# A change to a kernel

A Trainium2 kernel in raw Bass. Each change is traced through the code before it is run; then its result is given, and at the end why.

## The inputs

From the reference program:

~~~python
D_MODEL = 1024
BATCH = 1
SEQ = 512
DEPTH = 1
HEAD_DIM = 128
HEADS_PER_GROUP = 4
DILATION_GROUPS = ((128, 1), (512, 4), (2048, 16))
N_GROUPS = 3
ATT_WIDTH = HEADS_PER_GROUP * HEAD_DIM
QKV_WIDTH = N_GROUPS * ATT_WIDTH
BAND_BLOCK = 128
LRU_WIDTH = D_MODEL
LRU_BLOCKS = 16
LRU_BLOCK_DIM = LRU_WIDTH // LRU_BLOCKS
CONV_WIDTH = 4
LRU_C = 8.0
N_BRANCHES = 2
NORM_EPS = 1e-6
NEG_INF = -1e30
SPLIT_SIZES = (QKV_WIDTH, QKV_WIDTH, QKV_WIDTH, ATT_WIDTH, LRU_WIDTH, LRU_WIDTH, N_BRANCHES * D_MODEL)
IN_WIDTH = 3 * QKV_WIDTH + ATT_WIDTH + 2 * LRU_WIDTH + N_BRANCHES * D_MODEL
DEPTH_2 = 2
HEAD_DIM_2 = 64
GM_GROUPS = 4
GM_CHUNK = 128
GM_WIDTH = GM_GROUPS * HEAD_DIM_2
DA_HEADS = 4
DA_QK_DIM = HEAD_DIM_2 // 2
DA_V_DIM = HEAD_DIM_2
DA_QK_WIDTH = DA_HEADS * 2 * DA_QK_DIM
DA_WIDTH = DA_HEADS * DA_V_DIM
NSA_HEADS = 8
NSA_KV_GROUPS = 2
NSA_WIDTH = NSA_HEADS * HEAD_DIM_2
NSA_KV_WIDTH = NSA_KV_GROUPS * HEAD_DIM_2
CMP_LEN = 32
CMP_STRIDE = 16
SLC_LEN = 64
def setup_inputs(seed=0):
    out = dict(first_inputs(seed))
    for name, value in second_inputs(seed + 1).items():
        if name != "x":
            out[name + "_2"] = value
    return out
def setup_inputs(seed=0):
    import zlib
    import numpy as np
    out = dict(_drawn_inputs(seed))
    spreads = {}
    factors = {'b_mod': 4.075,
     'g_pre': 3.17,
     'conv_b': 6.705,
     'b_rg': 64.0,
     'b_ig': 52.069,
     'g_post': 3.913,
     'gm_ln_g_2': 8.0,
     'gm_b_s_2': 2.962,
     'da_lambda_2': 8.0,
     'da_sub_g_2': 6.299,
     'nsa_cmp_pe_2': 48.731}
    for name, (base, spread) in spreads.items():
        noise = np.random.default_rng([zlib.crc32(name.encode()), seed]).standard_normal(out[name].shape)
        drawn = base * np.exp(spread * noise) if base else spread * noise
        out[name] = __import__('jax').numpy.asarray(drawn.astype(out[name].dtype))
    for name, factor in factors.items():
        out[name] = (out[name] * factor).astype(out[name].dtype)
    return out
~~~

## The kernel

This version passes the check below. Parts that the changes do not touch are left out, as marked.

~~~python
import math
import numpy as np
import concourse.bass as bass
from concourse import mybir
F32 = mybir.dt.float32
F32R = mybir.dt.float32r
ALU = mybir.AluOpType
ACT = mybir.ActivationFunctionType
AX = mybir.AxisListType.X
NEG = -1.0e30
BIG = 3.0e38
EPS = 1e-6
S = 512
D = 1024
NK = 8
FULL, H0, H1 = slice(0, 512), slice(0, 256), slice(256, 512)
def host_constants():
# ... lines 18 to 21 left out
    c["ones"] = np.ones((128, 128), np.float32)
# ... lines 23 to 39 left out
    end = np.arange(32) * 16 + 31
    ok = (end[None, None, :] <= q[:, :, None]) & (np.arange(32) < 31)[None, None, :]
# ... lines 42 to 60 left out
    l2 = np.concatenate([co, si, *table(64, end)], 1)
# ... lines 62 to 65 left out
RES = ["ident", "ones", "bones", "tril", "C", "R64", "ca", "any", "quad"]
# ... lines 67 to 72 left out
    def up(self, key, by=1):
        self.n += by
        self.new[key] = self.n
        return self.sem, by
# ... lines 77 to 84 left out
    def up(self, key, lets=None):
        if lets is not None:
            self.let[lets] = (self.name, key)
        return super().up(key)
    def wait_ge(self, sig, key):
        v = sig.value(key)
        if v > self.seen.get(sig.name, 0):
            self.e.wait_ge(sig.sem, v)
            self.seen[sig.name] = v
# ... lines 94 to 100 left out
        before, self.held[i], self.at[key] = self.held[i], key, i
# ... lines 102 to 110 left out
    def add(name, w, c0, n, k0=0, nk=NK, kind="split"):
# ... lines 112 to 216 left out
def build(nc, A, out, old):
# ... lines 218 to 245 left out
    ident, ones = cst["ident"], cst["ones"]
    tmp = [sb(f"tmp{i}", 512) for i in range(5)]
    vec, small, rstd, nacc = sb("vec", 480), sb("small", 512), sb("rstd", 512), sb("nacc", 512)
# ... lines 249 to 254 left out
    sq7 = tmp[4]
# ... lines 256 to 286 left out
    rs2 = mg[0]
# ... lines 288 to 403 left out
    def dve_w(name, ahead=1, last=1):
        for i, h in due("dve", name, ahead, last):
            dve.wait_ge(w_hi, (i, h))
            o, r = half(w_los[place_of[i]], i, h)
            nc.vector.tensor_tensor(o, r, half(w_his[place_of[i]], i, h)[0].bitcast(F32), ALU.subtract).then_inc(
                *w_lo.up((i, h)))
# ... lines 410 to 462 left out
                    hook(i, k)
    def natural_block(name, key, t, u, tb):
        sl = slice(tb * 128, tb * 128 + 128)
        n = units[name][2]
        for k in range(NK):
            w1, w2 = u(k)
            nc.tensor.matmul(t[:, 0:n], h_lo[:, k, sl], w1, start=k == 0, stop=False)
            nc.tensor.matmul(t[:, 0:n], h_hi[:, k, sl], w2, start=False, stop=False)
            m = nc.tensor.matmul(t[:, 0:n], h_hi[:, k, sl], w1, start=False, stop=k == NK - 1)
        m.then_inc(*pe.up(key))
        unit_end[name, 0] = unit_end[name, 1] = key
    def ended(name):
        return unit_end[name, halves(index[name]) - 1]
    def turn(o, i):
        n = i.shape[0]
        return nc.tensor.transpose(o, i, ident[0:n, 0:n])
    H, AA = (h_hi, h_lo), (a_hi, a_lo)
    plan = ada_plan()
    ada = [(st, j) + job for st in ("b", ("f", 0, 0), ("f", 0, 1), ("f", 1, 0)) for j, job in enumerate(plan[st])]
    ada_no = {(st, j): n for n, (st, j, *_) in enumerate(ada)}
    ada_end = {st: ada_no[st, len(plan[st]) - 1] if plan[st] else None for st in plan}
    side_in = [sig(f"side{i}_in") for i in range(3)]
    swa = [sb(f"swa{i}", 2048, at=phase1 + 8192 * i) for i in range(3)]
    swb = [sb(f"swb{i}", 1024, at=at_a + 4096 + 16384 * i) for i in range(2)]
    swf = [sb(f"swf{i}", 2048, at=at_swf + 8192 * i) for i in range(3)]
    acc4 = [nacc[:, 0:256], nacc[:, 256:512], rstd[:, 0:256], rstd[:, 256:512]]
    acc4f = [nacc[:, 0:256], nacc[:, 256:512], tmp[4][:, 0:256], tmp[4][:, 256:512]]
    def ada_slot(n):
        st, j = ada[n][:2]
        if st == "b":
            return (j % 3, swa[j % 3]) if j < 8 else (j % 2, swb[j % 2])
        return j % 3, swf[j % 3]
    def ada_acc(n):
        st, j, _, _, wd, _ = ada[n]
        return (acc4 if st == "b" else acc4f)[j % 4][:, 0:wd]
    def sp_ada(n):
        st, j, w, c0, wd, _ = ada[n]
        i, t = ada_slot(n)
        same = [m for m in range(n) if ada_slot(m)[0] == i]
        if same:
            sp.wait_ge(dve, ("acc", same[-1]))
        nc.sync.dma_start(view(t, NK, wd), wview(w, c0, wd, 0, NK)).then_inc(*side_in[i].up(n, 16))
    def dve_ada(n):
        st, j, w, c0, wd, m = ada[n]
        i, t = ada_slot(n)
        v, acc = view(t, NK, wd), ada_acc(n)
        cv = csil[:, 8:16] if m else csil[:, 0:8]
        dve.wait_ge(side_in[i], n)
        if j >= 4:
            dve.wait_ge(pe, ("ada", n - 4))
        nc.vector.tensor_scalar(acc, v[:, 0, :], cv[:, 0:1], None, ALU.mult).then_inc(*dve.up(("acc0", n)))
        for k in range(1, NK):
            dve.wait_ge(dve, PREV)
            nc.vector.scalar_tensor_tensor(acc, v[:, k, :], cv[:, k:k + 1], acc, ALU.mult, ALU.add).then_inc(
                *dve.up(("acc", n) if k == NK - 1 else ("acc", n, k)))
    def pe_ada(n, ring):
        wd = ada[n][4]
        t = bank(("ada", n), ring)
        pe.wait_ge(dve, ("acc", n))
        for i in range(0, wd, 128):
            m = turn(t[:, i:i + 128], ada_acc(n)[:, i:i + 128])
        m.then_inc(*pe.up(("ada", n)))
    def dve_mod(n):
        st, j, w, c0, wd, m = ada[n]
        q, k = c0 // 128, wd // 128
        d = mod[m][:, q:q + k]
        dve.wait_ge(pe, ("ada", n))
        nc.vector.tensor_reduce(d, ps.of(("ada", n))[:, 0:wd].rearrange("p (m n) -> p m n", m=k), AX, ALU.add).then_inc(
            *dve.up(("mod0", n), lets=("ada", n)))
        dve.wait_ge(dve, PREV)
        bias = V(f"b_ada{m - 1}" if m else "b_mod")
        nc.vector.tensor_tensor(d, d, bias[:, q:q + k], ALU.add).then_inc(*dve.up(("mod", n)))
    COLS = (H0, H1, FULL)
    def act_square(st, c, hv, by):
        o = nacc if c == 0 else sq7 if c == NK - 1 else tmp[(c - 1) % 3]
        act.wait_ge(dve, by)
        if 0 < c < NK - 1 and c > 3:
            act.wait_ge(dve, ("na", st, c - 3, 2))
        src = outin if st == "b2" else x
        nc.scalar.activation(o[:, COLS[hv]], src[:, c, COLS[hv]], ACT.Square).then_inc(*act.up(("sq", st, c, hv)))
# ... lines 543 to 556 stand in the diff
            nc.scalar.preload_act_table_set("natural_log_exp_and_others")
            tables[0] = "ln_exp"
    def act_rstd(st, hv, key, lets, rstd=rstd):
        cols = COLS[hv]
        act.wait_ge(pe, key)
        ln_exp()
        nc.scalar.activation(rstd[:, cols], ps.of(lets)[:, cols], ACT.Ln, scale=1.0 / D, bias=eps_c).then_inc(
            *act.up(("ln", st, hv), lets=lets))
        act.wait_ge(act, PREV)
        nc.scalar.activation(rstd[:, cols], rstd[:, cols], ACT.Exp, scale=-0.5).then_inc(*act.up(("rstd", st, hv)))
    def act_modulate(st, hv, add, h_free, between=None):
        cols = COLS[hv]
        for c in range(NK):
            y = tmp[c % 4][:, cols]
            if c == 0 and h_free is not None:
                act.wait_ge(pe, h_free)
            act.wait_ge(dve, ("y", st, hv, c))
            nc.scalar.activation(h_hi[:, c, cols], y, ACT.Identity, bias=add[:, c:c + 1]).then_inc(*act.up(("hh", st, hv, c)))
            for f in (between or {}).get(c, ()):
                f()
    def dve_modulate(st, hv, mul, add, between=None, rstd=rstd):
        cols = COLS[hv]
        def low(c):
            dve.wait_ge(act, ("hh", st, hv, c))
            nc.vector.scalar_tensor_tensor(h_lo[:, c, cols], tmp[c % 4][:, cols], add[:, c:c + 1],
                                           h_hi[:, c, cols].bitcast(F32), ALU.add, ALU.subtract).then_inc(
                                               *dve.up(("h", st, hv, c)))
        for c in range(NK):
            if c == 0:
                dve.wait_ge(act, ("rstd", st, hv))
            if c >= 4:
                dve.wait_ge(dve, ("h", st, hv, c - 4))
            elif hv == 1:
                dve.wait_ge(dve, ("h", st, 0, c + 4))
            nc.vector.scalar_tensor_tensor(tmp[c % 4][:, cols], x[:, c, cols], mul[:, c:c + 1], rstd[:, cols], ALU.mult,
                                           ALU.mult).then_inc(*dve.up(("y", st, hv, c)))
            if c:
                low(c - 1)
            for f in (between or {}).get(c, ()):
                f()
        low(NK - 1)
    def act_split(key, c, src, by):
        act.wait_ge(dve, by)
        nc.scalar.activation(a_hi[:, c, :], src, ACT.Copy).then_inc(*act.up(("ah",) + key))
    def dve_split(key, c, src):
        dve.wait_ge(act, ("ah",) + key)
        nc.vector.tensor_tensor(a_lo[:, c, :], src, a_hi[:, c, :].bitcast(F32), ALU.subtract).then_inc(*dve.up(("a",) + key))
    TAIL = (4, 5, 6, 7)
    def pe_tail(st, nxt, blocks, nk, rows):
        for hv in range(2):
            for c, (name, u, c0) in zip(TAIL, blocks):
                key = ("t", st, c, hv)
                dense(name, [(key, bank(key, F_DENSE))], u, c0, AA, nk, rows=rows, cols=COLS[hv])
                if (c, hv) == (4, 1):
                    if nxt == "end":
                        pe_columns(0)
                    else:
                        pe_sums(nxt, 0)
                if (c, hv) == (6, 1) and nxt == "end":
                    for hf in range(2):
                        pe_finish(0, hf)
    def dve_xup(st, key, c, hv, gain):
        dve.wait_ge(pe, key)
        nc.vector.scalar_tensor_tensor(x[:, c, COLS[hv]], ps.of(key)[:, COLS[hv]], gain[:, c:c + 1], x[:, c, COLS[hv]],
                                       ALU.mult, ALU.add).then_inc(*dve.up(("x",) + key, lets=key))
    def first_of(st):
        return [("dq", st[1]), ("dk", st[1])] if st[0] == "m" else [("g", st, 0), ("u", st, 0)]
    def act_tail(st, nxt):
        ln_exp()
        for c in TAIL:
            act_square(nxt, c, 0, ("x", "t", st, c, 0))
            if c < 6 and nxt != "end":
                act_w(first_of(nxt)[0], 0, c - 4)
    def dve_tail(st, nxt, gain):
        for c in TAIL:
            dve_xup(st, ("t", st, c, 0), c, 0, gain)
            if c > 4:
# ... lines 634 to 639 stand in the diff
    def dve_second(st, b4, gain):
# ... lines 641 to 647 stand in the diff
    ssq, rs4, half_b, lam4 = small[:, 280:284], small[:, 284:288], small[:, 384:400], small[:, 240:248]
    def load_vectors(queue, g):
        r0 = 0
        for name, ap, n in groups[g]:
            if name.startswith("sub_g"):
                for hh in range(2):
                    queue.dma_start(vs[g][r0:r0 + 1, hh * 64:hh * 64 + 64], ap).then_inc(*ld_v[g].up(g, 16))
            else:
                queue.dma_start(vs[g][r0:r0 + n, 0:128], ap).then_inc(*ld_v[g].up(g, 16))
            r0 += n
    def sp_start():
        nc.sync.dma_start(res[:, 0:256], A["k_res"][:, 0:256]).then_inc(*ld_res[0].up(0, 16))
        for tb in range(4):
            nc.sync.dma_start(xs[tb][:, :], A["x"][0, tb * 128:tb * 128 + 128, :]).then_inc(*ld_x[tb].up(0, 16))
        for q in range(4):
            for a in range(2):
                nc.sync.dma_start(mw[q][:, :, a * 256:a * 256 + 256],
                                  wview(("w_mod", 0), a * 1024 + q * 256, 256, 0, NK)).then_inc(*ld_mw[q][a].up(0, 16))
            if q < 2:
                sp_raw(q)
            if q == 1:
                load_vectors(nc.sync, 1)
        sp_raw(2)
        sp.wait_ge(pool, "wg0")
        for t_, n in ((wrg, "w_rg"), (wig, "w_ig")):
            for par in range(2):
                d = t_[par * 64:par * 64 + 64, :].rearrange("p (c j) -> p c j", c=8)[:, :, par * 64:par * 64 + 64]
                nc.sync.dma_start(d, A[n][0].rearrange("(c t) i j -> t i c j", t=2)[par]).then_inc(*ld_wg.up(0, 16))
        nc.sync.dma_start(res[:, 256:], A["k_res"][:, 256:]).then_inc(*ld_res[1].up(0, 16))
        for g in range(2, len(groups)):
            load_vectors(nc.sync, g)
    def pe_vectors(g):
        n = vspan[g][1] - vspan[g][0]
        t = bank(("vec", g), (6,) if g < 2 else B_AUX)
        pe.wait_ge(ld_v[g], g)
        turn(t[:, 0:n], vs[g][0:n, 0:128]).then_inc(*pe.up(("vec", g)))
    def dve_vectors(g):
        a, b = vspan[g]
        dve.wait_ge(pe, ("vec", g))
        nc.vector.tensor_copy(vec[:, a:b], ps.of(("vec", g))[:, 0:b - a]).then_inc(*dve.up(("vec", g), lets=("vec", g)))
    def pe_start():
        pe.wait_ge(ld_res[0], 0)
        for tb in range(4):
            for hf in range(2):
                t = bank(("xt", tb, hf), B_DENSE)
                pe.wait_ge(ld_x[tb], 0)
                for c in range(4):
                    m = turn(t[:, c * 128:c * 128 + 128], xs[tb][:, (hf * 4 + c) * 128:(hf * 4 + c) * 128 + 128])
                m.then_inc(*pe.up(("xt", tb, hf)))
            if tb == 0:
                pe_vectors(0)
    def pe_rstd():
        t = bank(("nrm", "b1"), (7,))
        pe.wait_ge(dve, "diag")
        nc.tensor.matmul(t[:, :], ones, nacc[:, :], start=True, stop=True).then_inc(*pe.up(("nrm", "b1")))
    def pe_rows(q):
        t = bank(("mt", q), (4, 5))
        for a in range(2):
            pe.wait_ge(ld_mw[q][a], 0)
        pe.wait_ge(pool, "cb")
        for k in range(PRESUM[q], NK):
            nc.tensor.matmul(t[:, :], cb[k][:, :], mw[q][:, k, :], start=k == PRESUM[q], stop=False)
    def pe_presum(q):
        pe.wait_ge(dve, ("msum", q))
        nc.tensor.matmul(ps.of(("mt", q))[:, :], ones, msum[q][:, :], start=False, stop=True).then_inc(*pe.up(("mt", q)))
    def pe_norm(st, hv, cs):
        t = bank(("nrm", st, hv), F_AUX) if cs[0] == 0 else ps.of(("nrm", st, hv))
        for c in cs:
            pe.wait_ge(act, ("sqp", st, hv, c))
            nc.tensor.matmul(t[:, COLS[hv]], ones, tmp[c % 4][:, COLS[hv]], start=c == 0, stop=c == NK - 1).then_inc(
                *pe.up(("nrm", st, hv, c)))
    def act_norm(st, hv, c):
        act.wait_ge(dve, ("xo", hv, c))
        if c >= 4:
            act.wait_ge(pe, ("nrm", st, hv, c - 4))
        nc.scalar.activation(tmp[c % 4][:, COLS[hv]], x[:, c, COLS[hv]], ACT.Square).then_inc(*act.up(("sqp", st, hv, c)))
    def act_start():
        load_vectors(nc.scalar, 0)
        for tb in range(4):
            if tb == 2:
# ... lines 728 to 763 left out
    def dve_start():
# ... lines 765 to 774 left out
        for tb in range(4):
            nc.vector.tensor_scalar(nacc[:, tb * 128:tb * 128 + 128], ident, rs4[:, tb:tb + 1], None, ALU.mult).then_inc(
# ... lines 777 to 781 left out
        dve_w(("U", 0), 0)
        dve_low(0)
        dve_presum(1)
        dve_w(("U", 1), 0)
# ... lines 786 to 813 left out
    def dve_xn(q):
        dve.wait_ge(pe, ("nrm", "b1"))
        dve.wait_ge(dve, ("xt", 3, 1))
        for c in (2 * q, 2 * q + 1):
            nc.vector.tensor_tensor(xn[c][:, :], x[:, c, :], ps.of(("nrm", "b1"))[:, :], ALU.mult).then_inc(
                *dve.up(("xn", c), lets=("nrm", "b1") if c == NK - 1 else None))
    def dve_shift_scale(q):
# ... lines 821 to 824 left out
        for n in range(4):
            nc.vector.tensor_tensor_reduce(nacc[:, n * 128:n * 128 + 128], ps.of(("mt", q))[:, n * 128:n * 128 + 128], ident,
# ... lines 827 to 839 left out
    def pool_start():
# ... lines 841 to 846 left out
        for k in range(min(PRESUM), NK):
            v.tensor_scalar(cb[k][:, :], ones, csil[:, k:k + 1], None, ALU.mult).then_inc(
# ... lines 849 to 868 left out
        then(v.tensor_scalar(lam4, w3, -4.0, None, ALU.mult), "end")
# ... lines 870 to 917 left out
    def act_root(p):
        for c in (2 * p, 2 * p + 1):
            act.wait_ge(dve, ("om", c))
            nc.scalar.activation(tmp[c % 2 * 2][:, :], tmp[c % 2 * 2][:, :], use(ACT.Sqrt), scale=0.25).then_inc(
                *act.up(("sq", c)))
# ... lines 923 to 937 left out
    def dve_gates_of(p):
        for c in (2 * p, 2 * p + 1):
            l_, i_ = la[c % 4][:, :], ii[c % 4][:, :]
            dve.wait_ge(act, ("r", c))
            dve.wait_ge(pool, ("lam", "end"))
# ... lines 943 to 954 left out
    def dve_scan(p):
        for c in (2 * p, 2 * p + 1):
            i_, th = ii[c % 4][:, :], tmp[c % 2 * 2][:, :]
            dve.wait_ge(act, ("sq", c))
# ... lines 959 to 1048 left out
    def act_recurrent():
# ... lines 1050 to 1059 left out
        for p in (1, 2):
            nxt = ("L", p + 1) if p == 1 else ("Mb", 0)
# ... lines 1062 to 1066 left out
            act_w(nxt, 0, 0)
            act_gates_of(p)
            act_w(nxt, 0)
# ... lines 1070 to 1085 left out
    def dve_recurrent():
        dve_w(("L", 0), 0)
        dve_conv(0)
        dve_conv(1)
        dve_w(("U", 2), 0)
# ... lines 1091 to 1094 left out
        dve_w(("L", 1), 0, 0)
        dve_gates_of(0)
        dve_w(("L", 1), 0)
        dve_decay(0)
        for p in (1, 2):
            nxt = ("L", p + 1) if p == 1 else ("Mb", 0)
            dve_conv(2 * p + 2)
            dve_w(("U", 3) if p == 1 else ("L", 3), 0)
            dve_conv(2 * p + 3)
            dve_scan(p - 1)
            dve_w(nxt, 0, 0)
            dve_gates_of(p)
            dve_w(nxt, 0)
            dve_decay(p)
        dve_scan(2)
        dve_w(("Mb", 1), 0)
        dve_gates_of(3)
        dve_decay(3)
        dve_w(("pb", 0), 0, 0)
        dve_scan(3)
        dve_w(("pb", 0), 0)
        for s, name in enumerate(B_UNITS):
# ... lines 1117 to 1119 left out
            dve_w(name)
# ... lines 1121 to 1178 left out
        before = None
# ... lines 1180 to 1274 left out
        before = None
# ... lines 1276 to 1371 left out
    def dve_attention():
        att = None
        for s, name, j, done in att_sequence():
# ... lines 1375 to 1377 left out
            for m in range(4 if name[0] == "pa" else 2):
# ... lines 1379 to 1383 left out
                if m == 0:
                    dve_w(name, 1, 0 if name[0] == "G" else 1)
# ... lines 1386 to 1410 left out
                if m == 0 and name[0] == "G":
                    dve_att_end(done)
                    dve_w(name)
# ... lines 1414 to 1420 left out
    def pe_out():
        us = {}
        for hv in range(2):
            for q in range(4):
                if hv == 0:
                    us[q] = unit(("wo", q))
                if (hv, q) == (0, 0):
                    dense(("wo", q), [(("wo", c, hv), bank(("wo", c, hv), W_DENSE)) for c in range(2)], us[q], 0, H, NK,
                          lambda k: pe.wait_ge(dve, ("h", "wo", 0, k)), cols=COLS[hv])
                    continue
                for m in range(2):
                    key = ("wo", q * 2 + m, hv)
                    dense(("wo", q), [(key, bank(key, W_DENSE))], us[q], m * 128, H, NK, cols=COLS[hv])
                    if key == ("wo", 0, 1):
                        pe_sums("b2", 0)
                    elif key == ("wo", 2, 1):
                        pe_norm(("f", 0, 0), 0, (0, 1, 2, 3))
                    elif key == ("wo", 4, 1):
                        pe_norm(("f", 0, 0), 0, (4, 5, 6, 7))
    def act_wo(c, hv):
        cols = COLS[hv]
        o = nacc if c == 0 else sq7 if c == NK - 1 else tmp[(c - 1) % 3]
        act.wait_ge(pe, ("wo", c, hv))
        act.wait_ge(dve, "gp")
        act.wait_ge(dve, ("h", "wo", 0, c))
        nc.scalar.activation(outin[:, c, cols], ps.of(("wo", c, hv))[:, cols], ACT.Copy, scale=gp[:, c:c + 1]).then_inc(
            *act.up(("z", c, hv)))
        if 3 < c < NK - 1:
            act.wait_ge(dve, ("na", "b2", c - 3, hv))
        nc.scalar.activation(o[:, cols], ps.of(("wo", c, hv))[:, cols], ACT.Square).then_inc(
            *act.up(("sq", "b2", c, hv), lets=("wo", c, hv)))
    def act_out():
        for c in range(NK):
            act.wait_ge(dve, ("pa", c))
            if c == 0:
                act.wait_ge(pe, ended(("Ma", 3)))
            nc.scalar.activation(h_hi[:, c, :], outin[:, c, :], ACT.Copy).then_inc(*act.up(("hh", "wo", 0, c)))
        for c in range(NK):
            if c in (0, 2, 4):
                act_w(("wo", c // 2))
            act_wo(c, 0)
        st = ("f", 0, 0)
        ln_exp()
        act_wo(0, 1)
        act_rstd("b2", 0, ("nrm", "b2", 0), ("nrm", "b2", 0))
        for c in range(NK):
            act_norm(st, 0, c)
            if c == 1:
                act_wo(1, 1)
            elif c == 3:
                act_w(("wo", 3), 1, 0)
                act_wo(2, 1)
            elif c == 5:
                act_wo(3, 1)
        act_w(("wo", 3))
        act_wo(4, 1)
    def dve_wo_split(c):
        dve.wait_ge(act, ("hh", "wo", 0, c))
        nc.vector.tensor_tensor(h_lo[:, c, :], outin[:, c, :], h_hi[:, c, :].bitcast(F32), ALU.subtract).then_inc(
            *dve.up(("h", "wo", 0, c)))
    def dve_x(hv, between):
        cols = COLS[hv]
        def add(c):
            dve.wait_ge(dve, ("on", hv, c))
            nc.vector.tensor_tensor(x[:, c, cols], x[:, c, cols], outin[:, c, cols], ALU.add).then_inc(
                *dve.up(("xo", hv, c)))
        dve.wait_ge(act, ("rstd", "b2", hv))
        for c in range(NK):
            dve.wait_ge(act, ("z", c, hv))
            nc.vector.tensor_tensor(outin[:, c, cols], outin[:, c, cols], rstd[:, cols], ALU.mult).then_inc(
                *dve.up(("on", hv, c)))
            if c:
                add(c - 1)
            for f in between.get(c, ()):
                f()
        add(NK - 1)
    def dve_out():
        nc.vector.tensor_tensor(gp, mod[0][:, 16:24], V("g_post"), ALU.mult).then_inc(*dve.up("gp"))
        for c in range(4, NK):
            dve_wo_split(c)
# ... lines 1501 to 1507 stand in the diff
        dve_w(("wo", 3), 1, 0)
        dve_nacc("b2", 3, 1)
        dve_w(("wo", 3))
    def sp_out():
        for q in range(4):
            sp_raw(index["wo", q] + 2)
    def pe_first(st, units_, ring):
        us = [(name, unit(name), [(key, bank(key, ring)) for key in keys]) for name, keys in units_]
        for hv in range(2):
            for name, u, fills in us:
                def hook(j):
                    if hv or before(st) is None and name == us[0][0] and j != 3:
                        return
                    if before(st) is None and name == us[0][0]:
                        pe_sums("b2", 1)
                    elif before(st) is None and j in (1, 3, 5):
                        pe_norm(st, 1, {1: (0, 1), 3: (2, 3, 4), 5: (5, 6, 7)}[j])
                    elif before(st) is not None and name == us[0][0] and j == 4:
                        pe_sums(st, 1)
                dense(name, fills if hv else [(None, t) for _, t in fills], u, 0, H, NK,
                      lambda k: pe.wait_ge(dve, ("h", st, hv, k)), cols=COLS[hv], hook=hook)
    def act_to_h(st, add, h_free, b4, first):
        if b4 is None:
            act_rstd(st, 0, ("nrm", st, 0, 7), ("nrm", st, 0), rs2)
            act_modulate(st, 0, add, h_free, {1: [lambda: act_wo(5, 1)], 2: [lambda: act_w(first[1], 0, 0)],
                                              4: [lambda: act_wo(6, 1)], 5: [lambda: act_w(first[1], 0)],
                                              7: [lambda: act_wo(7, 1)]})
            return
        act_rstd(st, 0, ("nrm", st, 0), ("nrm", st, 0))
        act_square(st, 4, 1, ("x", "t", b4, 4, 1))
        second = act_second(st, b4)
        second[2] = [lambda: act_w(first[1], 0, 0)]
        second[4] = [lambda: act_w(first[1], 0)]
        act_modulate(st, 0, add, h_free, second)
    def act_to_h2(st, add, b4):
        if b4 is None:
            act_rstd("b2", 1, ("nrm", "b2", 1), ("nrm", "b2", 1))
            for c in range(NK):
                act_norm(st, 1, c)
            act_rstd(st, 1, ("nrm", st, 1, 7), ("nrm", st, 1), rs2)
        else:
            act_rstd(st, 1, ("nrm", st, 1), ("nrm", st, 1))
        act_modulate(st, 1, add, None)
# ... lines 1551 to 1557 stand in the diff
            dve_w(first_of(st)[1], 0)
    def before(st):
        return {("f", 0, 0): None, ("m", 0): ("f", 0, 0), ("f", 0, 1): ("m", 0), ("f", 1, 0): ("f", 0, 1),
                ("m", 1): ("f", 1, 0), ("f", 1, 1): ("m", 1), "end": ("f", 1, 1)}[st]
    def after(st):
        return {("f", 0, 0): ("m", 0), ("m", 0): ("f", 0, 1), ("f", 0, 1): ("f", 1, 0), ("f", 1, 0): ("m", 1),
                ("m", 1): ("f", 1, 1), ("f", 1, 1): "end"}[st]
    def ffn_units(st):
        n = 0
        for g, (f0, nf) in enumerate(GROUPS):
            for f in range(f0, f0 + nf, 2):
                yield n, ("g", st, f)
                yield n + 1, ("u", st, f)
                n += 2
            for q in range(4):
                yield n, ("d", st, g, q)
                n += 1
    def pe_ffn(st):
        first = ada_no.get((st, 0), 0)
        for n, name in ffn_units(st):
            if name[0] != "d":
                f = name[2]
                if n == 0:
                    pe_first(st, [((kind, st, 0), [(kind, st, 0), (kind, st, 1)]) for kind in "gu"], F_DENSE)
                elif n > 1:
                    u = unit(name)
                    for m in range(2):
                        key = (name[0], st, f + m)
                        dense(name, [(key, bank(key, F_DENSE))], u, m * 128, H, NK)
            else:
                _, _, g, q = name
                nf = GROUPS[g][1]
                if g == 2 and q == 2:
                    us = [("d", st, g, q_) for q_ in (2, 2, 3, 3)]
                    us = [(n_, unit(n_)) for n_ in us]
                    pe_tail(st, after(st), [(n_, u, i % 2 * 128) for i, (n_, u) in enumerate(us)], nf, range(nf))
                elif q == 0:
                    dense(name, [(("d", st, g, c), bank(("d", st, g, c), F_DENSE)) for c in range(2)], unit(name), 0, AA, nf,
                          lambda k: pe.wait_ge(dve, ("a", st, GROUPS[g][0] + k)))
                elif (g, q) != (2, 3):
                    u = unit(name)
                    for m in range(2):
                        key = ("d", st, g, q * 2 + m)
                        dense(name, [(key, bank(key, F_DENSE))], u, m * 128, AA, nf)
            if 0 <= n - 2 < len(plan[st]):
                pe_ada(first + n - 2, F_AUX)
    def act_ffn(st):
        _, l, i = st
        md = mod[1 + l]
        add = md[:, 48 * i:48 * i + 8]
        b4 = before(st)
        block2[0] = True
        h_free = ("wo", 7, 0) if b4 is None else ("gu", b4[1], 1) if b4[0] == "m" else ("u", b4, 21)
        act_to_h(st, add, h_free, b4, [("g", st, 0), ("u", st, 0)])
        for n, name in ffn_units(st):
            if n == 0:
                act_to_h2(st, add, b4)
                act_w(("u", st, 0), 1, 0)
            elif name[2:] != (2, 3):
                act_w(name)
            if name[0] == "g":
                for f in (name[2], name[2] + 1):
                    act.wait_ge(pe, ("g", st, f))
                    if f >= 4:
                        act.wait_ge(dve, ("a", st, f - 4))
                    nc.scalar.activation(tmp[f % 4][:, :], ps.of(("g", st, f))[:, :], use(ACT.Silu)).then_inc(
                        *act.up(("silu", st, f), lets=("g", st, f)))
            elif name[0] == "u":
                for f in (name[2], name[2] + 1):
                    g = min(f // 8, 2)
                    if g:
                        act.wait_ge(pe, ("d", st, g - 1, 7))
                    act_split((st, f), f - GROUPS[g][0], tmp[f % 4][:, :], ("mul", st, f))
            elif name[2] == 2:
                q = name[3]
                if q == 0 and plan[st]:
                    act.wait_ge(pe, ("ada", ada_end[st]))
                if q < 2:
                    for c in (2 * q, 2 * q + 1):
                        act_square(after(st), c, 2, ("x", "d", st, 2, c))
# ... lines 1638 to 1647 left out
    def dve_ffn(st):
# ... lines 1649 to 1651 left out
        add = md[:, k * 8:k * 8 + 8]
# ... lines 1653 to 1657 left out
        for n, name in ffn_units(st):
            if n == 0:
                if b4 is None:
                    dve_x(1, {})
                dve_modulate(st, 1, mu, add, None, rs2 if b4 is None else rstd)
            if name[2:] != (2, 3):
                dve_w(name)
# ... lines 1665 to 1674 left out
            elif name[0] == "d":
# ... lines 1676 to 1678 left out
                elif (g, q) != (2, 3):
                    for c in (2 * q, 2 * q + 1):
                        dve_xup(st, ("d", st, g, c), c, 2, hg)
                        if g == 2 and c > 1:
                            dve_nacc(after(st), c - 1, 2)
                    if g == 2 and q == 1:
                        dve_nacc(after(st), 3, 2)
# ... lines 1686 to 1749 left out
    def pe_da(l):
        od = [None]
        def step(s):
# ... lines 1753 to 1784 left out
            if s in (12, 20):
# ... lines 1786 to 1788 left out
                nc.tensor.matmul(t[:, :], cst["bones"], nacc[:, :], start=True, stop=True).then_inc(*pe.up(("db", l, c)))
# ... lines 1790 to 1804 left out
    def dve_da(l):
# ... lines 1806 to 1821 left out
        for s in range(22):
# ... lines 1823 to 1841 left out
            if s in (17, 21):
# ... lines 1843 to 1845 left out
                nc.vector.scalar_tensor_tensor(nacc[:, :], o, lv[:, 7:8], rstd[:, :], ALU.mult, ALU.mult).then_inc(
                    *dve.up(("dx", l, c)))
                dve_split((("m", l), 2 + c), 2 + c, nacc[:, :])
            yield
    def act_da(l):
# ... lines 1851 to 1856 left out
        for s in range(22):
# ... lines 1858 to 1872 left out
            if s in (11, 19):
# ... lines 1874 to 1880 left out
                nc.scalar.activation(nacc[:, :], o, ACT.Square).then_inc(*act.up(("dsq", l, c)))
# ... lines 1882 to 1888 left out
            if s in (17, 21):
                c = s // 21
                act_split((("m", l), 2 + c), 2 + c, nacc[:, :], ("dx", l, c))
# ... lines 1892 to 1929 left out
    def act_hidden_silu(l, m):
# ... lines 1931 to 1934 left out
        nc.scalar.activation(z, z, use(ACT.Ln), bias=ones[0:64, 0:1]).then_inc(*act.up(("h4", l, m)))
# ... lines 1936 to 2057 left out
    def pe_nsa(l):
# ... lines 2059 to 2111 left out
        def bias_rows():
            t = bank(("bs", l), N_TR)
            pe.wait_ge(ld_bs, l)
            for g in range(4):
                m = nc.tensor.matmul(t[g % 2 * 64:g % 2 * 64 + 64, g // 2 * 128:g // 2 * 128 + 128], ones[0:1, 0:64],
# ... lines 2117 to 2311 left out
        st = ("m", l)
        pe_first(st, [((n, l), [(n, l, 0), (n, l, 1)]) for n in ("dq", "dk")], M_FIRST)
# ... lines 2314 to 2411 left out
    def act_mixer(l):
        st, b4 = ("m", l), ("f", l, 0)
        add = mod[1 + l][:, 24:32]
# ... lines 2415 to 2496 left out
        nxt = after(st)
        for c in range(4):
            act_square(nxt, c, 2, ("x", "o2", l, c))
        act_tail(st, nxt)
    def dve_mixer(l):
        st, b4 = ("m", l), ("f", l, 0)
        md = mod[1 + l]
        add, gain = md[:, 24:32], md[:, 40:48]
# ... lines 2505 to 2521 left out
        dve_w(("xa", l))
        dve_rope(l, 0)
        dve_rope(l, 1)
        dve_w(("dv", l))
# ... lines 2526 to 2535 left out
        dve_w(("nq", l, 0), 2, 0)
        steps(1)
        dve_rope(l, 4)
        dve_w(("nq", l, 0), 2)
# ... lines 2540 to 2542 left out
        dve_w(("nq", l, 1), 2, 0)
        steps(1)
        dve_rope(l, 6)
        dve_w(("nq", l, 1), 2)
# ... lines 2547 to 2556 left out
        dve_w(("kk", l), 2, 0)
        steps(1)
        dve_rope(l, 8)
        dve_w(("kk", l), 2)
# ... lines 2561 to 2565 left out
        dve_w(("vv", l), 2)
# ... lines 2567 to 2572 left out
        for name in (("gv", l), ("gu", l)):
            next(nsa)
            dve_w(name, 1, 0)
            next(nsa)
            dve_w(name)
            for _ in range(6):
                next(nsa)
        for c in range(NK):
            for _ in range(2):
                next(nsa)
            if c % 4 < 2:
                dve_w(("o1", l, c // 4), 1, c % 4)
# ... lines 2585 to 2587 left out
        dve_w(("o2", l, 0))
        dve_w(("o2", l, 1))
        nxt = after(st)
        for c in range(4):
            dve_xup(st, ("o2", l, c), c, 2, gain)
            if c > 1:
                dve_nacc(nxt, c - 1, 2)
        dve_nacc(nxt, 3, 2)
        dve_tail(st, nxt, gain)
# ... lines 2597 to 2640 left out
    def pe_columns(hv):
        t = bank(("nrm", "end", hv), F_AUX)
        if hv:
            pe_finish(2, 1, (4, 5, 6))
        pe.wait_ge(dve, ("na", "end", 6, hv))
        pe.wait_ge(act, ("sq", "end", 7, hv))
        for tb in (2 * hv, 2 * hv + 1):
            cols = slice(tb * 128, tb * 128 + 128)
            nc.tensor.matmul(t[:, tb:tb + 1], nacc[:, cols], ones[:, 0:1], start=True, stop=False)
            m = nc.tensor.matmul(t[:, tb:tb + 1], sq7[:, cols], ones[:, 0:1], start=False, stop=True)
        m.then_inc(*pe.up(("nrm", "end", hv)))
# ... lines 2652 to 2667 left out
    def act_columns(hv):
        act.wait_ge(pe, ("nrm", "end", hv))
        cols = slice(2 * hv, 2 * hv + 2)
        nc.scalar.activation(fin_rs[:, cols], ps.of(("nrm", "end", hv))[:, cols], ACT.Ln, scale=1.0 / D, bias=eps_c).then_inc(
            *act.up(("ln", "end", hv), lets=("nrm", "end", hv)))
        act.wait_ge(act, PREV)
        nc.scalar.activation(fin_rs[:, cols], fin_rs[:, cols], ACT.Exp, scale=-0.5).then_inc(*act.up(("rstd", "end", hv)))
    def act_finish(tb, hf):
        key = ("out", tb, hf)
        act.wait_ge(pe, key)
        act.wait_ge(act, ("rstd", "end", tb // 2))
        nc.scalar.activation(end_slot(2 * tb + hf)[:, :], ps.of(key)[:, :], ACT.Identity, scale=fin_rs[:, tb:tb + 1]).then_inc(
            *act.up(key, lets=key))
    def act_end():
        b4 = ("f", 1, 1)
        act_columns(0)
        for c in (4, 5, 6):
            act_square("end", c, 1, ("x", "t", b4, c, 1))
        act_finish(0, 0)
        act_finish(0, 1)
        act_square("end", 7, 1, ("x", "t", b4, 7, 1))
# ... lines 2689 to 2696 left out
    def dve_end():
        b4 = ("f", 1, 1)
        def gain(c, hv=None):
            cols = FULL if hv is None else COLS[hv]
            dve.wait_ge(act, ("sq", "end", c, 2 if hv is None else hv))
            nc.vector.tensor_scalar(x[:, c, cols], x[:, c, cols], V("final_g", c, 1), None, ALU.mult).then_inc(
                *dve.up(("fin", c) if hv is None else ("fin", hv, c)))
        def finish(tb, hf):
            key = ("out", tb, hf)
            dve.wait_ge(pe, key)
            dve.wait_ge(act, ("rstd", "end", tb // 2))
# ... lines 2708 to 2711 left out
        dve_nacc("end", 4, 1)
# ... lines 2713 to 2715 left out
        dve_nacc("end", 5, 1)
# ... lines 2717 to 2720 left out
        dve_nacc("end", 6, 1)
# ... lines 2722 to 2798 left out
def kernel(**inputs):
# ... lines 2800 to 2802 left out
    arrays.update(host_constants())
# ... lines 2804 to 2807 left out
~~~

## The check

Each version is built for the chip and then run in the instruction-level simulator with its race detector on. The run must end, and the outputs must be finite and agree with the reference within bounds. A version can fail by a data race, a semaphore race, a deadlock, NaN or inf, wrong values, a read of memory that it has not written, or a refusal by the build. The simulator fills memory that was never written with NaN and refuses most reads of bytes that still belong to an earlier tile. The race detector takes semaphore waits and drains, with what follows from them, as order. Queue order serves between TensorE's matmuls and transposes, except in the row-tile case below; on another engine it does not order a compute instruction's write after an earlier compute instruction's read, whatever the distance. It also counts as data races, when nothing orders them, two engines on one PSUM bank and 32-partition quadrant, reads included; two matmuls from different row tiles of one tiling mode into one bank and quadrant; and two Pool instructions in which different Q7 cores both read or both write the same 16 partitions, the cores being counted from each operand's start partition. A wait on an engine's compute instruction covers its earlier compute instructions. Most reads of SBUF or PSUM bytes last written under another tensor's name are refused, padding included.

## Change 1, to the kernel above

~~~diff
--- before.py
+++ after.py
@@ -543,14 +543,13 @@
     def dve_nacc(st, c, hv):
         dve.wait_ge(act, ("sq", st, c, hv))
         dve.wait_ge(dve, PREV)
-        nc.vector.tensor_tensor(nacc[:, COLS[hv]], nacc[:, COLS[hv]], tmp[(c - 1) % 3][:, COLS[hv]], ALU.add).then_inc(
+        sq = sq7 if c == NK - 1 else tmp[(c - 1) % 3]
+        nc.vector.tensor_tensor(nacc[:, COLS[hv]], nacc[:, COLS[hv]], sq[:, COLS[hv]], ALU.add).then_inc(
             *dve.up(("na", st, c, hv)))
     def pe_sums(st, hv):
         t = bank(("nrm", st, hv), F_AUX)
-        pe.wait_ge(dve, ("na", st, 6, hv))
-        nc.tensor.matmul(t[:, COLS[hv]], ones, nacc[:, COLS[hv]], start=True, stop=False)
-        pe.wait_ge(act, ("sq", st, 7, hv))
-        nc.tensor.matmul(t[:, COLS[hv]], ones, sq7[:, COLS[hv]], start=False, stop=True).then_inc(*pe.up(("nrm", st, hv)))
+        pe.wait_ge(dve, ("na", st, 7, hv))
+        nc.tensor.matmul(t[:, COLS[hv]], ones, nacc[:, COLS[hv]], start=True, stop=True).then_inc(*pe.up(("nrm", st, hv)))
     tables = [None]
     def ln_exp():
         if tables[0] != "ln_exp":
@@ -634,6 +633,8 @@
                 dve_nacc(nxt, c - 1, 0)
             if 4 < c < 7 and nxt != "end":
                 dve_w(first_of(nxt)[0], 0, c - 5)
+        if nxt != "end":
+            dve_nacc(nxt, 7, 0)
         dve_xup(st, ("t", st, 4, 1), 4, 1, gain)
     def act_second(st, b4):
         return {2 * c - 9: [lambda c=c: act_square(st, c, 1, ("x", "t", b4, c, 1))] for c in TAIL[1:]}
@@ -641,7 +642,8 @@
         def update(c):
             dve_xup(b4, ("t", b4, c, 1), c, 1, gain)
         return {0: [lambda: dve_nacc(st, 4, 1)], 1: [lambda: update(5)], 2: [lambda: dve_nacc(st, 5, 1)],
-                3: [lambda: update(6)], 4: [lambda: dve_nacc(st, 6, 1)], 5: [lambda: update(7)],}
+                3: [lambda: update(6)], 4: [lambda: dve_nacc(st, 6, 1)], 5: [lambda: update(7)],
+                6: [lambda: dve_nacc(st, 7, 1)]}
     ld_res, ld_v = [sig(f"res{i}_in") for i in range(2)], [sig(f"vec{g}_in") for g in range(len(groups))]
     ld_x, ld_mw = [sig(f"x{i}_in") for i in range(4)], [[sig(f"mw{q}{a}_in") for a in range(2)] for q in range(4)]
     ld_wg = sig("gates_in")
@@ -1501,7 +1503,7 @@
         for c in range(NK):
             if c in (0, 2, 4):
                 dve_w(("wo", c // 2))
-            if 0 < c < 7:
+            if c:
                 dve_nacc("b2", c, 0)
         dve_x(0, {4: [lambda: dve_nacc("b2", 1, 1)]})
         dve_nacc("b2", 2, 1)
@@ -1551,7 +1553,8 @@
     def dve_to_h(st, add, b4, gain):
         if b4 is None:
             dve_modulate(st, 0, mu, add, {0: [lambda: dve_nacc("b2", 4, 1)], 2: [lambda: dve_nacc("b2", 5, 1)],
-                                          4: [lambda: dve_w(first_of(st)[1], 0, 0)], 5: [lambda: dve_nacc("b2", 6, 1)]}, rs2)
+                                          4: [lambda: dve_w(first_of(st)[1], 0, 0)], 5: [lambda: dve_nacc("b2", 6, 1)],
+                                          6: [lambda: dve_nacc("b2", 7, 1)]}, rs2)
             dve_w(first_of(st)[1], 0)
         else:
             dve_modulate(st, 0, mu, add, dve_second(st, b4, gain))
~~~

### Trace

1. The diff, hunk by hunk.
 - `dve_nacc`: for `c == 7` the second operand becomes `sq7` (`tmp[4]`) instead of `tmp[(c - 1) % 3]`.
 - `pe_sums`: one matmul over `nacc` with `start=True, stop=True` replaces two. It waits on DVE's `("na", st, 7, hv)`. The wait on ACT's `("sq", st, 7, hv)` and the `sq7` matmul go.
 - `dve_tail`: adds `dve_nacc(nxt, 7, 0)` before the `(4, 1)` update, unless `nxt` is `"end"`.
 - `dve_second`: adds entry 6, `dve_nacc(st, 7, 1)`.
 - `dve_out`: `if c:` admits `dve_nacc("b2", 7, 0)`.
 - `dve_to_h`, `b4 is None`: adds entry 6, `dve_nacc("b2", 7, 1)`.

2. Operand legality. The new add is a VectorE `tensor_tensor` of two [128, 256] fp32 SBUF tiles, the same shape as the other `nacc` adds with `hv` of 0 or 1. The single matmul clears the bank's bits with `start` and overwrites its 256 columns; the Trainium skill's PSUM page says a first matmul so flagged overwrites the data. The sum of eight squares is the same total in a different order. This closes on values.

3. Who writes `sq7` before the new reads? `act_square` and `act_wo` both pick `sq7` for `c == NK - 1` and increment `("sq", st, 7, hv)`. `dve_nacc` opens with `dve.wait_ge(act, ("sq", st, c, hv))`, so the written columns are complete, and `dve.wait_ge(dve, PREV)` orders the read of `nacc`.

4. Is the next write of `sq7` ordered after DVE's new read? The next ACT write in a tail has `act.wait_ge(dve, by)` with `by = ("x", "t", st, 7, hv)`, a DVE instruction much later than the read, and a wait covers earlier ones. `dve_ada` also writes `tmp[4]` through `acc4f` for `j % 4` of 2 and 3; on DVE the distance alone would not order it, but the accumulation loop for `j = 0` contains `dve.wait_ge(dve, PREV)`, which covers the earlier read. No race here from the printed lines.

5. First half at `"b2"`, `dve_out`. For `c = 7` DVE waits on `("sq", "b2", 7, 0)`. `act_out` runs `act_wo(c, 0)` for all eight `c`; `act_wo(7, 0)` needs `("wo", 7, 0)` from PE, `"gp"` and `("h", "wo", 0, 7)`. In `pe_out` all of `hv = 0` precedes `pe_sums("b2", 0)`, which is issued after `("wo", 0, 1)`. `"gp"` and the splits come from lines before or at the head of `dve_out`. The sum then waits on `na 7`. No cycle is visible.

6. Tails, first half. `pe_tail` issues all four `hv = 0` outputs, then `(4, 1)`, then `pe_sums(nxt, 0)`. DVE's order is four updates with their sums, then `na 7`, then the `(4, 1)` update. ACT's `act_square(nxt, 7, 0, ...)` waits only on the update of 7. Each wait points to something issued earlier. For `"end"`, `pe_columns` still reads `nacc` and `sq7` apart, and the new add is skipped, so nothing is counted twice.

7. Tails, second half, `dve_second`. In `dve_modulate` a trip `c` issues `y(c)`, then `low(c - 1)`, then `between[c]`. Trip 5 ends with `update(7)`. Trip 6 issues `y(6)`, `low(5)` (needs `hh 5`), then the new `na 7`, which waits on `("sq", st, 7, 1)`. On ACT, `act_second` puts the square of 7 at index 2*7-9 = 5, after `hh 5`, and it waits on `update(7)`, already issued at trip 5. ACT reaches it without needing `y(6)` or `y(7)`. PE waits for `na 7` in the hook at `j == 4`, and nothing printed in DVE's trips 5 and 6 needs a PE result after that hook. This closes.

8. The `b4 is None` path, `st = ("f", 0, 0)`: does the same hold? `before(("f", 0, 0))` is `None`, so this path runs once in every build. ACT calls `act_modulate(st, 0, add, h_free, {1: [act_wo(5, 1)], ..., 4: [act_wo(6, 1)], ..., 7: [lambda: act_wo(7, 1)]})`. Here `act_wo(7, 1)` sits at index 7, not 5.

9. ACT's queue by hand. Trip 6: wait `y(6)`, issue `hh 6`. Trip 7: `act.wait_ge(dve, ("y", st, hv, c))` for `c = 7`, issue `hh 7`, then `act_wo(7, 1)`, whose second activation increments `("sq", "b2", 7, 1)`. `act_out` issues only `act_wo(0..4, 1)` in the second half, so no earlier call supplies this key.

10. DVE's queue by hand. Trip 5: `y(5)`, `low(4)`, `na("b2", 6, 1)`, whose square comes from ACT index 4: reachable. Trip 6: `y(6)`, `low(5)`, then the new `dve_nacc("b2", 7, 1)`, opening with `dve.wait_ge(act, ("sq", "b2", 7, 1))`. Trip 7, behind that wait, would issue `y(7)`.

11. Joining the two: DVE stands at `sq b2 7 1`; ACT increments that only after `hh 7`; `hh 7` stands behind the wait on `y(7)`; `y(7)` is behind DVE's wait. Could `seen` drop DVE's wait? It drops one only if a wait on ACT at that value or higher was already made, and DVE's latest was `hh 5`, an earlier count. Each engine issues its own stream in order, so neither passes its wait.

12. Weighing. Steps 2 to 7 leave the other hunks ordered. Step 11 is a two-engine cycle between ACT and DVE, met on every schedule at the first FFN's first-half modulation, before any output. PE then also stalls, waiting for `na("b2", 7, 1)`. The forecast is a hang.

Verdict before the run: it deadlocks (chance of passing: 2 in 100).

### Result

The version deadlocked.

~~~text
DeadlockException: Deadlock detected!
simulate(): machine quiescent with 58 timeline(s) still parked — deadlock:
  core 0 I-15686: parked on SemWait { wait: SyncWait { sync_type: semaphore, id: 102, ant_name: Some("dve_done"), wait_mode: sem_ge_imm, wait_value: Some(616), wait_reg: None }, receive_overhead_ns: 8 }
  core 0 I-19413: parked on SemWait { wait: SyncWait { sync_type: semaphore, id: 101, ant_name: Some("act_done"), wait_mode: sem_ge_imm, wait_value: Some(244), wait_reg: None }, receive_overhead_ns: 11 }
  core 0 I-23952: parked on SemWait { wait: SyncWait { sync_type: semaphore, id: 102, ant_name: Some("dve_done"), wait_mode: sem_ge_imm, wait_value: Some(929), wait_reg: None }, receive_overhead_ns: 35 }
[cut]
~~~

## Trying a fix

Step 11 found this cycle: likely `act_done` 244 is DVE parked on `("sq", "b2", 7, 1)`, and `dve_done` 616 ACT on `("y", st, 0, 7)`. The add must follow `y(7)`; index 7 supplies that, whereas moving `act_wo(7, 1)` would reorder ACT.

~~~diff
--- before.py
+++ after.py
@@ -1555,5 +1555,5 @@
             dve_modulate(st, 0, mu, add, {0: [lambda: dve_nacc("b2", 4, 1)], 2: [lambda: dve_nacc("b2", 5, 1)],
                                           4: [lambda: dve_w(first_of(st)[1], 0, 0)], 5: [lambda: dve_nacc("b2", 6, 1)],
-                                          6: [lambda: dve_nacc("b2", 7, 1)]}, rs2)
+                                          7: [lambda: dve_nacc("b2", 7, 1)]}, rs2)
             dve_w(first_of(st)[1], 0)
         else:
~~~

At trip 7 DVE issues `y(7)` and `low(6)` before the add. ACT can then issue `hh 7` and `act_wo(7, 1)`, whose PE result precedes the sum, so the add and `low(7)` can proceed. PE waits for the add at `j == 3`, but DVE needs nothing later from PE in that trip. The remaining risk is a left-out writer of `tmp[4]` that relied on the removed PE read; the printed writers appear ordered. Chance of passing: 88 in 100.

The patched version passed the check.

The run confirms the placement: nothing hangs and the values agree; it was not run on a chip. The patch cures the fault and keeps the whole change. `low(7)` now stands behind the wait for `act_wo(7, 1)`, so it cannot overlap that square. The ordinary path needs no mending, and no hunk was tested alone. Assigning 244 to VectorE and 616 to ScalarE was a guess that the run does not settle, since the printed messages name no waiting engine.

## Why change 1 failed

Each engine's wait stands in its own stream ahead of later instructions, so an engine must not wait for a producer that needs something it issues only later. The rule comes from the code; the PSUM page adds that the ScalarE and VectorE queues are strict FIFO.

Before the change TensorE itself waited on `("sq", st, 7, hv)`, so VectorE stayed free to issue `y` 7. By the code's semaphore waits a chip would hang as well (not run).

The trace in hindsight. The forecast was right. Step 11 decided it, joining the two queues that steps 9 and 10 wrote out. Recounted: `2 * c - 9` gives 1, 3 and 5 for c of 5, 6 and 7, so the ordinary path squares column 7 ahead of entry 6.

Step 5 relied partly on unprinted splits for columns 0 to 3. The patched version keeps the other new `dve_nacc` calls and passes, so no fault of theirs shows in the check; step 4's ordering of `tmp[4]` still rests partly on lines left out.

To carry over. When work moves to another engine and so takes a wait on a producer, find at which loop trip the producer's engine issues that increment, separately for every path that uses the hook table, and check that it needs nothing the waiting engine issues later.
